# Adaptive-norm decoder layer: convolution, attention, retention, short convolution, and squared-ReLU feed-forward

A Trainium2 kernel in Tile, and a series of changes to it. Each change is traced through the code, then its result is given.

The kernel runs one decoder layer over 1024 prompt tokens and eight samples of eight tokens, feature-major, in three column chunks `CH`. Every product with a `w_in`, `w_out`, `w_ff1` or `w_ff2` weight is split into `hi` and `lo` parts of type `F32R` and summed by three matmuls per step into one of four `mm` PSUM banks, while most other products rotate over four `pm` banks. The tile `M` first holds the input and then, row pair by row pair, the results of the four mixers: retention, attention, long convolution and short convolution. The long convolution's taps are queued as closures in `background` and issued by `pump` between projections; the output projection and a squared-ReLU feed-forward follow in `x1`. Tile dependencies order the engines, and a tag's slot passes on once every access to its earlier tile has finished.

## The inputs

The reference program's inputs, by name, type and shape:

~~~text
x_prompt: float32 [1, 1024, 1024]
x_sample: float32 [8, 8, 1024]
c_prompt: float32 [1, 1024]
c_sample: float32 [8, 1024]
state_ret: float32 [1, 8, 4, 64, 64]
cache_swa_k: float32 [1, 8, 128, 2, 64]
cache_swa_v: float32 [1, 8, 128, 2, 64]
state_conf: float32 [1, 8, 30, 256]
state_sconv: float32 [1, 8, 2, 256]
ada_w: float32 [1, 1024, 6144]
ada_b: float32 [1, 6144]
norm1_g: float32 [1, 1024]
norm2_g: float32 [1, 1024]
w_in: float32 [1, 1024, 2816]
q_norm_g: float32 [1, 64]
k_norm_g: float32 [1, 64]
attn_sinks: float32 [1, 4]
conf_dw: float32 [1, 31, 256]
conf_ln_g: float32 [1, 256]
conf_ln_b: float32 [1, 256]
sconv_dw: float32 [1, 3, 256]
w_out: float32 [1, 1024, 1024]
w_ff1: float32 [1, 1024, 4096]
w_ff2: float32 [1, 4096, 1024]
~~~

## The kernel

This version passes the check below.

~~~python
from contextlib import ExitStack
import numpy as np
import concourse.bass as bass
import concourse.tile as tile
from concourse import mybir
from concourse._compat import with_exitstack
F32 = mybir.dt.float32
F32R = mybir.dt.float32r
AF = mybir.ActivationFunctionType
ALU = mybir.AluOpType
AX = mybir.AxisListType
PSUM = bass.MemoryType.PSUM
P = 128
D = 1024
NT = 1088
SEQ = 1024
NB = 8
NS = 8
FF = 4096
EPS = 1e-6
CH = [(0, 384), (384, 384), (768, 320)]
PROMPT = [384, 384, 256]
G = 4
NEG = -1.0e30
MA, MB, MC, MD = 0, 2, 4, 6
IN_BLOCKS = (
    ["cb0", "ca0", "cb1", "ca1", "ak", "av", "aq0", "aq1"]
    + ["rq0", "rq1", "rk0", "rk1", "sc0", "sh0", "rv0", "rv1", "sc1", "sh1", "rg0", "rg1", "sb0", "sb1"]
)
def in_columns():
    start = {"rq": 0, "rk": 256, "rv": 512, "rg": 768, "ak": 1280, "av": 1408, "ca": 1536, "cb": 1792,
             "sb": 2048, "sc": 2304, "sh": 2560}
    cols = []
    for b in IN_BLOCKS:
        if b.startswith("aq"):
            g = int(b[2])
            for kv in range(2):
                s = 1024 + (kv * 2 + g) * 64
                cols += range(s, s + 64)
        else:
            s = start[b[:2]] + (128 * int(b[2]) if len(b) == 3 else 0)
            cols += range(s, s + 128)
    return np.array(cols)
def mixed_rows():
    rows = list(range(256))
    for g in range(2):
        for kv in range(2):
            s = 256 + (kv * 2 + g) * 64
            rows += range(s, s + 64)
    return np.array(rows + list(range(512, 1024)))
def pack(parts):
    at, where = 0, {}
    for name, a in parts:
        where[name] = (at, a.shape[1])
        at += a.shape[1]
    out = np.zeros((P, at), np.float32)
    for name, a in parts:
        s, n = where[name]
        out[: a.shape[0], s : s + n] = a
    return out, where
def shape_constants():
    f = np.float64
    heads = np.arange(4, dtype=f)
    logg = np.log1p(-np.exp2(-5.0 - heads))
    slope = np.exp2(-8.0 * (heads + 1.0) / 4)
    j, i = np.arange(P, dtype=f)[:, None], np.arange(P, dtype=f)[None, :]
    def decay(n, lg):
        d = np.arange(n, dtype=f)[None, :] - np.arange(n, dtype=f)[:, None]
        return np.where(d >= 0, np.exp(np.maximum(d, 0) * lg), 0.0) * 0.125
    rmask = np.stack([np.stack([decay(P, logg[2 * pr + hh]) for pr in range(2)], 1) for hh in range(2)], 1)
    smask = np.zeros((64, 2, 2, 64))
    for hh in range(2):
        for pr in range(2):
            for b in range(NB):
                smask[b * 8 : b * 8 + 8, hh, pr, b * 8 : b * 8 + 8] = decay(8, logg[2 * pr + hh])
    def qdec(n, reps):
        out = np.zeros((P, 2, n * reps))
        for hh in range(2):
            for pr in range(2):
                out[hh * 64 : hh * 64 + 64, pr] = np.tile(np.exp((np.arange(n) + 1.0) * logg[2 * pr + hh]), reps)
        return out
    kdec = np.exp((P - 1.0 - np.arange(P))[:, None] * logg[None]) * 0.125
    kdec_s = np.tile(np.exp((7.0 - np.arange(8))[:, None] * logg[None]), (NB, 1)) * 0.125
    cdec = np.zeros((P, 2))
    cdec_s = np.zeros((P, 2))
    for hh in range(2):
        for pr in range(2):
            cdec[hh * 64 : hh * 64 + 64, pr] = np.exp(P * logg[2 * pr + hh])
            cdec_s[hh * 64 : hh * 64 + 64, pr] = np.exp(8 * logg[2 * pr + hh])
    own = np.zeros((64, NB))
    for b in range(NB):
        own[b * 8 : b * 8 + 8, b] = 1.0
    dist = (np.arange(P)[:, None] + P) - np.arange(2 * P)[None, :]
    ok = (dist >= 0) & (dist <= P)
    bias = np.stack([np.where(ok, -slope[h] * dist, NEG) for h in range(4)], 1)
    dist = (np.arange(8)[:, None] + P) - np.arange(P + 8)[None, :]
    ok = (dist >= 0) & (dist <= P)
    bias_s = np.stack([np.where(ok, -slope[h] * dist, NEG) for h in range(4)], 0).reshape(32, P + 8)
    bias_s = np.tile(bias_s, (4, 1))
    blocks = np.kron(np.eye(2), np.ones((64, 64))) / 64.0
    first = [("ident", np.eye(P)), ("ones", np.full((P, P), 1.0 / D)), ("bd", blocks), ("cen", np.eye(P) - blocks)]
    mix = [("kdec", kdec), ("kdec_s", kdec_s), ("cdec", cdec), ("cdec_s", cdec_s), ("own", own)]
    attn = [("bias", bias.reshape(P, -1)), ("bias_s", bias_s)]
    ret = [
        ("rmask", rmask.reshape(P, -1)), ("smask", smask.reshape(64, -1)),
        ("qdec", qdec(P, 1).reshape(P, -1)), ("qdec_s", qdec(8, NB).reshape(P, -1)),
    ]
    f32 = lambda parts: [(n, np.asarray(a, np.float32)) for n, a in parts]
    return f32(first), f32(mix), f32(attn), f32(ret)
OUT_ORDER = (4, 5, 2, 3, 6, 7, 0, 1)
@with_exitstack
def decoder_step(ctx: ExitStack, tc: tile.TileContext, A, O, where):
    nc = tc.nc
    PE, ACT, DVE, POOL = nc.tensor, nc.scalar, nc.vector, nc.gpsimd
    cp = ctx.enter_context(tc.tile_pool(name="cp", bufs=1))
    hp = ctx.enter_context(tc.tile_pool(name="hp", bufs=2))
    wp = ctx.enter_context(tc.tile_pool(name="wp", bufs=3))
    pp = ctx.enter_context(tc.tile_pool(name="pp", bufs=1, space=PSUM))
    serial = [0]
    def nm(s):
        serial[0] += 1
        return f"{s}_{serial[0]}"
    def view(t, which, name, rows=P):
        s, n = where[which][name]
        return t[:rows, s : s + n]
    group = {"load": None, "users": []}
    after = mybir.DependencyInfo(mybir.DependencyClass.NoSync, mybir.DependencyReason.DATA)
    def table(name):
        load = ACT.preload_act_table_set(name)
        for n in group["users"]:
            tc.add_manual_dep(load.ins, n, after, reason="table")
        group["load"], group["users"] = load, []
    def act(out, in_, func, **kw):
        i = ACT.activation(out, in_, func, **kw)
        tc.add_manual_dep(i.ins, group["load"].ins.name, after, reason="table")
        group["users"].append(i.ins.name)
    cfirst = cp.tile([P, A["cfirst"].shape[1]], F32, tag="cfirst", name="cfirst")
    ACT.dma_start(cfirst, A["cfirst"])
    first = lambda n: view(cfirst, "cfirst", n)
    ident, ones, bd, cen = first("ident"), first("ones"), first("bd"), first("cen")
    g1, g2, ada_b = first("g1"), first("g2"), first("ada_b")
    eps = cp.tile([P, 2], F32, tag="eps", name="eps")
    DVE.memset(eps[:, 0:1], EPS)
    DVE.memset(eps[:, 1:2], EPS / 4)
    mod = cp.tile([P, 48, 9], F32, tag="mod", name="mod")
    a1 = cp.tile([P, 8, 9], F32, tag="a1", name="a1")
    a2 = cp.tile([P, 8, 9], F32, tag="a2", name="a2")
    turn = {"mm": 0, "pm": 0}
    def bank(kind, n=4):
        turn[kind] += 1
        return pp.tile([P, 512], F32, tag=f"{kind}{turn[kind] % n}", name=nm(kind))
    def mm_psum(w):
        return bank("mm")[:, :w]
    def misc_psum():
        return bank("pm")
    def weight(src, lo_engine):
        raw = wp.tile([P, 1024], F32, tag="w", name=nm("w"), bufs=2)
        nc.sync.dma_start(raw, src)
        return raw, lo_engine
    def weight_split(raw, lo_engine):
        hi = wp.tile([P, 1024], F32R, tag="wh", name=nm("wh"), bufs=2)
        lo = wp.tile([P, 1024], F32R, tag="wl", name=nm("wl"), bufs=2)
        ACT.copy(hi, raw)
        lo_engine.tensor_tensor(out=lo, in0=raw, in1=hi, op=ALU.subtract)
        return hi, lo
    def product(ps, hi, lo, act, ks, w0=lambda n: n * P):
        n = len(ks)
        for x, k in enumerate(ks):
            ah, al = act(k)
            wh, wl = hi[:, w0(x) : w0(x) + P], lo[:, w0(x) : w0(x) + P]
            PE.matmul(ps, wh, ah, start=x == 0, stop=False)
            PE.matmul(ps, wh, al, start=False, stop=False)
            PE.matmul(ps, wl, ah, start=False, stop=x == n - 1)
    def act_tiles():
        return [[[hp.tile([P, 4, CH[c][1]], F32R, tag=f"{p}{c}", name=nm(f"{p}{c}")) for p in ("hi", "lo")]
                 for half in range(2)] for c in range(3)]
    def act_of(tiles, c):
        return lambda k: (tiles[c][k // 4][0][:, k % 4, :], tiles[c][k // 4][1][:, k % 4, :])
    def rstd(ps, w, r, t, e=0):
        ev = EPS if e == 0 else EPS / 4
        act(r, ps, AF.Ln, bias=eps[:, e : e + 1])
        act(r, r, AF.Exp, scale=-0.5)
        DVE.scalar_tensor_tensor(t, ps, ev, r, ALU.add, ALU.mult)
        DVE.scalar_tensor_tensor(t, t, -0.5, r, ALU.mult, ALU.mult)
        DVE.scalar_tensor_tensor(r, t, 1.5, r, ALU.add, ALU.mult)
    def modulated(tiles, c, k, src, r, a, b, t):
        hi, lo = tiles[c][k // 4]
        hi, lo = hi[:, k % 4, :], lo[:, k % 4, :]
        w = PROMPT[c]
        DVE.scalar_tensor_tensor(t[:, :w], src[:, :w], a[:, k, 0:1], r[:, :w], ALU.mult, ALU.mult)
        if k % 2:
            ACT.activation(t[:, :w], t[:, :w], AF.Identity, bias=b[:, k, 0:1])
            ACT.copy(hi[:, :w], t[:, :w])
            POOL.tensor_tensor(out=lo[:, :w], in0=t[:, :w], in1=hi[:, :w], op=ALU.subtract)
        else:
            ACT.activation(hi[:, :w], t[:, :w], AF.Identity, bias=b[:, k, 0:1])
            DVE.scalar_tensor_tensor(lo[:, :w], t[:, :w], b[:, k, 0:1], hi[:, :w], ALU.add, ALU.subtract)
        if c == 2:
            sv = t[:, w : w + 64]
            s3 = sv.rearrange("p (b q) -> p b q", b=NB)
            POOL.tensor_tensor(out=sv, in0=src[:, w : w + 64], in1=r[:, w : w + 64], op=ALU.mult)
            POOL.tensor_tensor(out=s3, in0=s3, in1=a[:, k, 1:9].unsqueeze(2).to_broadcast([P, NB, NS]), op=ALU.mult)
            POOL.tensor_tensor(out=s3, in0=s3, in1=b[:, k, 1:9].unsqueeze(2).to_broadcast([P, NB, NS]), op=ALU.add)
            ACT.copy(hi[:, w : w + 64], sv)
            POOL.tensor_tensor(out=lo[:, w : w + 64], in0=sv, in1=hi[:, w : w + 64], op=ALU.subtract)
    with ExitStack() as gctx:
        gp = gctx.enter_context(tc.tile_pool(name="gp", bufs=1))
        M = gp.tile([P, 8, NT], F32, tag="M", name="M")
        cm = gp.tile([P, A["cmix"].shape[1]], F32, tag="cmix", name="cmix")
        ca = gp.tile([P, A["cattn"].shape[1]], F32, tag="cm", name="cattn")
        def tmp(w=384):
            return gp.tile([P, 384], F32, tag="tmp", name=nm("tmp"), bufs=4)[:, :w]
        ct = first("ct").rearrange("p (k n) -> p k n", k=8)
        sc = cp.tile([P, 8, 32], F32, tag="sc", name="sc")
        POOL.memset(sc, 0.0)
        table("silu_and_others")
        act(sc[:, :, 0:9], ct, AF.Silu)
        def ada_finish(s, ps):
            flat = gp.tile([P, 2056], F32, tag="ws", name=nm("adaf"), bufs=2)[:, :512]
            ACT.copy(flat, ps)
            pt = misc_psum()
            for j in range(4):
                PE.transpose(pt[:, j * P : (j + 1) * P], flat[:, j * P : (j + 1) * P], ident)
            src = pt.rearrange("p (j g n) -> p g j n", j=4, g=4)[:, :, :, 0:9]
            dst = mod[:, s * 16 : (s + 1) * 16, :].rearrange("p (g j) n -> p g j n", g=4)
            b = ada_b[:, s * 16 : (s + 1) * 16].rearrange("p (g j) -> p g j", g=4)
            DVE.tensor_tensor(out=dst, in0=src, in1=b.unsqueeze(3).to_broadcast([P, 4, 4, 9]), op=ALU.add)
        def ada_k(ps, stage_of, k):
            for g in range(4):
                PE.matmul(ps[32 * g : 32 * g + 32, :], sc[:, k, :], stage_of(g), start=k == 0, stop=k == 7,
                          tile_position=(0, 32 * g))
        xT = A["xT"]
        nc.sync.dma_start(M[:, :, 0:384], xT[:, :, 0:384])
        ps_ada = misc_psum()
        slots = [(c, p) for c in range(3) for p in ("hi", "lo")]
        for k in range(8):
            st = []
            for half in range(2):
                c, p = slots[(2 * k + half) % 6]
                t = hp.tile([P, 1024], F32, tag=f"{p}{c}", name=nm("ada0"))
                nc.sync.dma_start(t, A["ada_w"][0, k, half])
                st.append(t)
            ada_k(ps_ada, lambda g: st[g // 2][:, (g % 2) * 512 : (g % 2 + 1) * 512], k)
        loaded = {}
        def fetch(i):
            if i < len(IN_BLOCKS) and i not in loaded:
                loaded[i] = weight(A["w_in"][i], POOL)
        fetch(0)
        fetch(1)
        for c in (1, 2):
            c0, w = CH[c]
            nc.sync.dma_start(M[:, :, c0 : c0 + w], xT[:, :, c0 : c0 + w])
        table("natural_log_exp_and_others")
        r1 = []
        r1_all = gp.tile([P, NT], F32, tag="t1", name="r1")
        for c, (c0, w) in enumerate(CH):
            ps = mm_psum(w)
            for k in range(8):
                q = tmp(w)
                ACT.activation(q, M[:, k, c0 : c0 + w], AF.Square)
                PE.matmul(ps, ones, q, start=k == 0, stop=k == 7)
            r = r1_all[:, c0 : c0 + w]
            rstd(ps, w, r, tmp(w))
            r1.append(r)
        ada_finish(0, ps_ada)
        DVE.scalar_tensor_tensor(a1, mod[:, 8:16, :], 1.0, g1.unsqueeze(2).to_broadcast([P, 8, 9]), ALU.add, ALU.mult)
        nc.sync.dma_start(cm, A["cmix"])
        nc.sync.dma_start(ca, A["cattn"])
        cmv = lambda n, rows=P: view(cm, "cmix", n, rows)
        st_conf, st_sc = A["st_conf"], A["st_sconv"]
        h = act_tiles()
        for c, (c0, w) in enumerate(CH):
            for k in range(8):
                modulated(h, c, k, M[:, k, c0 : c0 + w], r1[c], a1, mod[:, 0:8, :], tmp(w))
        def project(names, evac):
            idx = [IN_BLOCKS.index(n) for n in names]
            ws = []
            for i in idx:
                fetch(i)
                ws.append(weight_split(*loaded[i]))
            for c, (c0, w) in enumerate(CH):
                for n, (hi, lo) in zip(names, ws):
                    ps = mm_psum(w)
                    product(ps, hi, lo, act_of(h, c), range(8))
                    evac(n, c, c0, w, ps)
        background = []
        def pump(n):
            for _ in range(min(n, len(background))):
                background.pop(0)()
        def ada_later(s):
            ps = misc_psum()
            for k in range(8):
                t = gp.tile([P, 2056], F32, tag="ws", name=nm("ada"), bufs=2)
                for half in range(2):
                    nc.sync.dma_start(t[:, half * 1024 : (half + 1) * 1024], A["ada_w"][s, k, half])
                ada_k(ps, lambda g: t[:, g * 512 : (g + 1) * 512], k)
            ada_finish(s, ps)
        glu = [gp.tile([P, 30 + SEQ + NB * 38], F32, tag=f"glu{j}", name=f"glu{j}") for j in range(2)]
        glu_s = [g[:, 30 + SEQ :].rearrange("p (b t) -> p b t", b=NB) for g in glu]
        for j in range(2):
            POOL.memset(glu[j][:, 0:30], 0.0)
            nc.sync.dma_start(glu_s[j][:, :, 0:30], st_conf[:, j])
        def tokens(ap, c, w, f):
            f(ap[:, : PROMPT[c]], 0)
            if c == 2:
                f(ap[:, PROMPT[c] : w].rearrange("p (b q) -> p b q", b=NB), 1)
        def evac_c(n, c, c0, w, ps):
            j = int(n[2])
            sg = M[:, MC + j, c0 : c0 + w]
            if n.startswith("cb"):
                act(sg, ps, AF.Sigmoid)
            else:
                pw = PROMPT[c]
                DVE.tensor_tensor(out=glu[j][:, 30 + c0 : 30 + c0 + pw], in0=ps[:, :pw], in1=sg[:, :pw], op=ALU.mult)
                if c == 2:
                    b3 = lambda t: t[:, pw:w].rearrange("p (b q) -> p b q", b=NB)
                    DVE.tensor_tensor(out=glu_s[j][:, :, 30:38], in0=b3(ps), in1=b3(sg), op=ALU.mult)
        cdw = cmv("cdw").rearrange("p (j t) -> p j t", j=2)
        def conv_ops(j):
            spans = [(M[:, MC + j, s : s + 512], lambda t, s=s: glu[j][:, s + t : s + t + 512]) for s in (0, 512)]
            spans.append((M[:, MC + j, SEQ:].rearrange("p (b q) -> p b q", b=NB), lambda t: glu_s[j][:, :, t : t + 8]))
            e, ops = DVE, background
            for t in range(31):
                for dst, src in spans:
                    if t == 0:
                        ops.append(lambda dst=dst, src=src: e.tensor_scalar_mul(dst, src(0), cdw[:, j, 0:1]))
                    else:
                        ops.append(lambda dst=dst, src=src, t=t: e.scalar_tensor_tensor(
                            dst, src(t), cdw[:, j, t : t + 1], dst, ALU.mult, ALU.add))
        def conv_out():
            for j in range(2):
                nc.sync.dma_start(O["conf_p"][:, j], glu[j][:, SEQ : SEQ + 30])
                nc.sync.dma_start(O["conf_s"][:, j], glu_s[j][:, :, 8:38])
        def conf_silu(c):
            c0, w = CH[c]
            for j in range(2):
                y = M[:, MC + j, c0 : c0 + w]
                act(y, y, AF.Silu, bias=cmv("cln_b")[:, j : j + 1], scale=cmv("cln_g")[:, j : j + 1])
        def conf_norm(c):
            c0, w = CH[c]
            y = [M[:, MC + j, c0 : c0 + w] for j in range(2)]
            t = tmp(w)
            POOL.tensor_tensor(out=t, in0=y[0], in1=y[1], op=ALU.add)
            ps = misc_psum()[:, :w]
            PE.matmul(ps, ones, t, start=True, stop=True)
            for j in range(2):
                DVE.scalar_tensor_tensor(y[j], ps, -4.0, y[j], ALU.mult, ALU.add)
            sq = [tmp(w), tmp(w)]
            for j in range(2):
                ACT.activation(sq[j], y[j], AF.Square)
            POOL.tensor_tensor(out=sq[0], in0=sq[0], in1=sq[1], op=ALU.add)
            ps = misc_psum()[:, :w]
            PE.matmul(ps, ones, sq[0], start=True, stop=True)
            r = tmp(w)
            rstd(ps, w, r, sq[1], 1)
            for j in range(2):
                DVE.scalar_tensor_tensor(y[j], y[j], 0.5, r, ALU.mult, ALU.mult)
        kT = gp.tile([P, NT], F32, tag="t1", name="kT")
        kk = gp.tile([P, NB, P + 8], F32, tag="t2", name="kk")
        vc = gp.tile([P, NB, P], F32, tag="t3", name="vc")
        vT = gp.tile([P, NT], F32, tag="t4", name="vT")
        vtok = gp.tile([P, 8, P], F32, tag="t5", name="vtok")
        vnew = M[:8, MD, 0:1024].rearrange("p (b f) -> p b f", b=NB)
        nc.sync.dma_start(kk[:, :, 0:P], A["cache_k"])
        nc.sync.dma_start(vc, A["cache_v"])
        def head_norm(dst, ps, w, g):
            q = tmp(w)
            ACT.activation(q, ps, AF.Square)
            pv = misc_psum()[:, :w]
            PE.matmul(pv, bd, q, start=True, stop=True)
            r = tmp(w)
            rstd(pv, w, r, q)
            DVE.scalar_tensor_tensor(dst, ps, g, r, ALU.mult, ALU.mult)
        def evac_ab(n, c, c0, w, ps):
            if n == "av":
                ACT.copy(vT[:, c0 : c0 + w], ps)
                return
            if n == "ak":
                head_norm(kT[:, c0 : c0 + w], ps, w, cmv("kg"))
                if c == 2:
                    POOL.tensor_copy(kk[:, :, P:], kT[:, SEQ:].rearrange("p (b q) -> p b q", b=NB))
                return
            head_norm(M[:, MB + int(n[2]), c0 : c0 + w], ps, w, cmv("qg"))
        def values():
            for q in range(2):
                pt = misc_psum()
                for j in range(4):
                    n = 4 * q + j
                    PE.transpose(pt[:, j * P : (j + 1) * P], vT[:, n * P : (n + 1) * P], ident)
                ACT.copy(vtok[:, 4 * q : 4 * q + 4, :], pt.rearrange("p (a b) -> p a b", a=4))
            for q in range(2):
                pt = misc_psum()
                for j in range(4):
                    b = 4 * q + j
                    PE.transpose(pt[:8, j * P : (j + 1) * P], vT[:, SEQ + b * 8 : SEQ + b * 8 + 8], ident)
                ACT.copy(vnew[:, 4 * q : 4 * q + 4, :], pt[:8].rearrange("p (a b) -> p a b", a=4))
            nc.sync.dma_start(O["k_p"], kT[:, SEQ - P : SEQ])
            nc.sync.dma_start(O["v_p"], vtok[:, 7, :])
            nc.sync.dma_start(O["k_s"], kk[:, :, 8:])
            nc.sync.dma_start(O["v_s"][0 : P - 8], vc[8:P])
            nc.sync.dma_start(O["v_s"][P - 8 :], vnew)
        bias = view(ca, "cattn", "bias").rearrange("p (h k) -> p h k", h=4)
        sinks = cmv("sinks").rearrange("p (h k) -> p h k", k=1)
        def softmax(s, small, nrow):
            DVE.tensor_reduce(out=small[:, 0:nrow], in_=s, axis=AX.X, op=ALU.max)
            DVE.tensor_scalar_mul(small[:, 4 : 4 + nrow], small[:, 0:nrow], -1.0)
            for a in range(nrow):
                act(s[:, a, :], s[:, a, :], AF.Exp, bias=small[:, 4 + a : 5 + a], accum_out=small[:, 8 + a : 9 + a])
            DVE.reciprocal(small[:, 12 : 12 + nrow], small[:, 8 : 8 + nrow])
        def attend(n):
            lo = 0 if n else P
            nk = 2 * P - lo
            k0 = max(n - 1, 0) * P
            ws = gp.tile([P, 2056], F32, tag="ws", name=nm("ws"), bufs=2)
            small = gp.tile([P, 16], F32, tag="small", name=nm("small"), bufs=2)
            s = ws[:, 0:1028].rearrange("p (h k) -> p h k", h=4)
            pT = ws[:, 1028:2052].rearrange("p (v b g q) -> p v b g q", v=2, b=2, g=2)
            pss = [misc_psum().rearrange("p (g k) -> p g k", g=2) for kv in range(2)]
            for g in range(2):
                for kv in range(2):
                    PE.matmul(pss[kv][:, g, :nk], M[kv * 64 : kv * 64 + 64, MB + g, n * P : (n + 1) * P],
                              kT[kv * 64 : kv * 64 + 64, k0 : k0 + nk], start=True, stop=True)
            POOL.tensor_copy(s[:, :, 256:257], sinks)
            for kv in range(2):
                DVE.scalar_tensor_tensor(s[:, 2 * kv : 2 * kv + 2, lo:256], pss[kv][:, :, :nk], 0.125,
                                         bias[:, 2 * kv : 2 * kv + 2, lo:], ALU.mult, ALU.add)
            softmax(s[:, :, lo:], small, 4)
            p = s[:, :, lo:256]
            DVE.tensor_tensor(out=p, in0=p, in1=small[:, 12:16].unsqueeze(2).to_broadcast([P, 4, nk]), op=ALU.mult)
            kbs = range(2) if n else range(1, 2)
            for kv in range(2):
                pt = misc_psum().rearrange("p (b g q) -> p b g q", b=2, g=2)
                for b in kbs:
                    for g in range(2):
                        PE.transpose(pt[:, b, g, :], s[:, 2 * kv + g, b * P : (b + 1) * P], ident)
                ACT.copy(pT[:, kv, kbs[0] :], pt[:, kbs[0] :])
            po = misc_psum()[:, 0:256]
            for b in kbs:
                for kv in range(2):
                    PE.matmul(po[kv * 64 : kv * 64 + 64, :], vtok[:, n - 1 + b, kv * 64 : kv * 64 + 64],
                              pT[:, kv, b].rearrange("p g q -> p (g q)"), start=b == kbs[0], stop=b == 1)
            ACT.copy(M[:, MB : MB + 2, n * P : (n + 1) * P], po.rearrange("p (g q) -> p g q", g=2))
        def attend_sample():
            qz = M[:, MD + 1, 0:256].rearrange("p (b r) -> p b r", b=NB)
            POOL.memset(qz, 0.0)
            for g in range(2):
                for kv in range(2):
                    r = slice(kv * 64, kv * 64 + 64)
                    POOL.tensor_copy(qz[r, :, kv * 16 + g * 8 : kv * 16 + g * 8 + 8],
                                     M[r, MB + g, SEQ:].rearrange("p (b q) -> p b q", b=NB))
            for q in range(2):
                po = misc_psum()[:, 0:128].rearrange("p (b r) -> p b r", b=4)
                ws = gp.tile([P, 2056], F32, tag="ws", name=nm("ws"), bufs=2)
                small = gp.tile([P, 16], F32, tag="small", name=nm("small"), bufs=2)
                s = ws[:, 0:137].unsqueeze(1)
                ps = misc_psum()[:, 0:136]
                for j in range(4):
                    PE.matmul(ps[32 * j : 32 * j + 32, :], qz[:, 4 * q + j, :], kk[:, 4 * q + j, :], start=True, stop=True,
                              tile_position=(0, 32 * j))
                POOL.tensor_copy(s[:, 0, 136:137], cmv("sinks_s"))
                DVE.scalar_tensor_tensor(s[:, 0, 0:136], ps, 0.125, view(ca, "cattn", "bias_s"), ALU.mult, ALU.add)
                softmax(s, small, 1)
                DVE.tensor_scalar_mul(s[:, 0, 0:136], s[:, 0, 0:136], small[:, 12:13])
                pt = misc_psum()
                PE.transpose(pt[:, 0:P], s[:, 0, 0:P], ident)
                PE.transpose(pt[:8, P : 2 * P], s[:, 0, P : P + 8], ident)
                pT = ws[:, 256:512]
                ACT.copy(pT[:, 0:P], pt[:, 0:P])
                ACT.copy(pT[:8, P:], pt[:8, P : 2 * P])
                for j in range(4):
                    b = 4 * q + j
                    PE.matmul(po[:, j, :], vc[:, b, :], pT[:, 32 * j : 32 * j + 32], start=True, stop=False)
                    PE.matmul(po[:, j, :], vnew[:, b, :], pT[:8, P + 32 * j : P + 32 * j + 32], start=False, stop=True)
                for kv in range(2):
                    r = slice(kv * 64, kv * 64 + 64)
                    for g in range(2):
                        t0 = SEQ + 32 * q
                        DVE.tensor_copy(M[r, MB + g, t0 : t0 + 32].rearrange("p (b q) -> p b q", b=4),
                                        po[r, :, kv * 16 + g * 8 : kv * 16 + g * 8 + 8])
        ret = {}
        def ret_begin():
            ret["k"] = [gp.tile([P, NT], F32, tag=f"t{t}", name=f"rk{j}") for j, t in ((0, 2), (1, 4))]
            ret["v"] = [gp.tile([P, NT], F32, tag=f"t{t}", name=f"rv{j}") for j, t in ((0, 1), (1, 5))]
            ret["s_in"] = gp.tile([P, NB, 2, 64], F32, tag="t3", name="s_in")
            nc.sync.dma_start(ret["s_in"], A["st_ret"])
            cr = gp.tile([P, A["cret"].shape[1]], F32, tag="cm", name="cret")
            nc.sync.dma_start(cr, A["cret"])
            crv = lambda n, rows=P: view(cr, "cret", n, rows)
            ret["rmask"] = crv("rmask").rearrange("p (h j i) -> p h j i", h=2, j=2)
            ret["smask"] = crv("smask", 64).rearrange("p (h j i) -> p h j i", h=2, j=2)
            ret["qdec"] = crv("qdec").rearrange("p (j i) -> p j i", j=2)
            ret["qdec_s"] = crv("qdec_s").rearrange("p (j i) -> p j i", j=2)
        def evac_r(n, c, c0, w, ps):
            j = int(n[2])
            if n.startswith("rq"):
                ACT.copy(M[:, MA + j, c0 : c0 + w], ps)
            else:
                ACT.copy(ret[n[1]][j][:, c0 : c0 + w], ps)
        def ret_chunk(n):
            sample = n == 8
            t0, w = (SEQ, 64) if sample else (n * P, P)
            k, v = ret["k"], ret["v"]
            rows = slice(0, w)
            pt = misc_psum()[:w, :].rearrange("p (a j f) -> p a j f", a=2, j=2)
            for j in range(2):
                PE.transpose(pt[:, 0, j, :], k[j][:, t0 : t0 + w], ident)
                PE.transpose(pt[:, 1, j, :], v[j][:, t0 : t0 + w], ident)
            ws = gp.tile([P, 2056], F32, tag="ws", name=nm("ws"), bufs=2)
            kv = ws[:, 0:512].rearrange("p (a f) -> p a f", a=2)
            kd = cmv("kdec_s" if sample else "kdec")[rows]
            DVE.tensor_tensor(out=kv[rows, 0].rearrange("p (h d) -> p h d", h=4),
                              in0=pt[:, 0].rearrange("p j (h d) -> p (j h) d", h=2),
                              in1=kd.unsqueeze(2).to_broadcast([w, 4, 64]), op=ALU.mult)
            ACT.copy(kv[rows, 1], pt[:, 1].rearrange("p j f -> p (j f)"))
            q = M[:, MA : MA + 2, t0 : t0 + w]
            qd = ws[:, 512 : 512 + 2 * w].rearrange("p (j i) -> p j i", j=2)
            if n:
                POOL.tensor_tensor(out=qd, in0=q, in1=ret["qdec_s" if sample else "qdec"], op=ALU.mult)
            aT = []
            pa = [misc_psum()[:w, 0 : 2 * w].rearrange("p (j i) -> p j i", j=2) for hh in range(2)]
            for j in range(2):
                for hh in range(2):
                    r = slice(hh * 64, hh * 64 + 64)
                    PE.matmul(pa[hh][:, j, :], k[j][r, t0 : t0 + w], M[r, MA + j, t0 : t0 + w], start=True, stop=True)
            for hh in range(2):
                a = ws[rows, 768 + 2 * w * hh : 768 + 2 * w * (hh + 1)].rearrange("p (j i) -> p j i", j=2)
                DVE.tensor_tensor(out=a, in0=pa[hh], in1=ret["smask" if sample else "rmask"][:, hh], op=ALU.mult)
                aT.append(a)
            po = misc_psum()[:, 0 : 2 * w].rearrange("p (j i) -> p j i", j=2)
            pi = misc_psum()[:, 0 : 2 * w].rearrange("p (j i) -> p j i", j=2) if sample else None
            s_in = ret["s_in"] if sample else ret.get("s")
            for j in range(2):
                for hh in range(2):
                    r = slice(hh * 64, hh * 64 + 64)
                    c0 = j * P + hh * 64
                    PE.matmul(po[r, j, :], kv[rows, 1, c0 : c0 + 64], aT[hh][:, j, :], start=True, stop=n == 0 or sample)
                if sample:
                    for b in range(NB):
                        for hh in range(2):
                            r = slice(hh * 64, hh * 64 + 64)
                            PE.matmul(pi[r, j, 8 * b : 8 * b + 8], s_in[r, b, j, :], qd[r, j, 8 * b : 8 * b + 8],
                                      start=True, stop=True)
                elif n:
                    for hh in range(2):
                        r = slice(hh * 64, hh * 64 + 64)
                        PE.matmul(po[r, j, :], s_in[r, j, :], qd[r, j, :], start=False, stop=True)
            if sample:
                for j in range(2):
                    pS = misc_psum().rearrange("p (b e) -> p b e", b=NB)
                    for hh in range(2):
                        c0 = j * P + hh * 64
                        vm = ws[:64, 1024 + 512 * hh : 1536 + 512 * hh].rearrange("p (b e) -> p b e", b=NB)
                        POOL.tensor_tensor(out=vm, in0=kv[rows, 1, c0 : c0 + 64].unsqueeze(1).to_broadcast([64, NB, 64]),
                                           in1=cmv("own", 64).unsqueeze(2).to_broadcast([64, NB, 64]), op=ALU.mult)
                        PE.matmul(pS[hh * 64 : hh * 64 + 64].rearrange("p b e -> p (b e)"), kv[rows, 0, c0 : c0 + 64],
                                  vm.rearrange("p b e -> p (b e)"), start=True, stop=True)
                    DVE.scalar_tensor_tensor(s_in[:, :, j, :], s_in[:, :, j, :], cmv("cdec_s")[:, j : j + 1], pS,
                                             ALU.mult, ALU.add)
                nc.sync.dma_start(O["ret_s"], s_in)
            else:
                pS = misc_psum()[:, 0:P].rearrange("p (j e) -> p j e", j=2)
                for j in range(2):
                    for hh in range(2):
                        c0 = j * P + hh * 64
                        PE.matmul(pS[hh * 64 : hh * 64 + 64, j, :], kv[:, 0, c0 : c0 + 64], kv[:, 1, c0 : c0 + 64],
                                  start=True, stop=True)
                s = gp.tile([P, 2, 64], F32, tag="s", name=nm("s"), bufs=2)
                if n == 0:
                    DVE.tensor_copy(s, pS)
                else:
                    for j in range(2):
                        DVE.scalar_tensor_tensor(s[:, j, :], s_in[:, j, :], cmv("cdec")[:, j : j + 1], pS[:, j, :],
                                                 ALU.mult, ALU.add)
                ret["s"] = s
                if n == 7:
                    nc.sync.dma_start(O["ret_p"], s)
            ACT.copy(q, po)
            if sample:
                DVE.tensor_tensor(out=q, in0=pi, in1=q, op=ALU.add)
        def ret_norm(c):
            c0, w = CH[c]
            for j in range(2):
                o = M[:, MA + j, c0 : c0 + w]
                ps = misc_psum()[:, :w]
                PE.matmul(ps, cen, o, start=True, stop=True)
                sq = tmp(w)
                ACT.activation(sq, ps, AF.Square)
                ACT.copy(o, ps)
                pv = misc_psum()[:, :w]
                PE.matmul(pv, bd, sq, start=True, stop=True)
                r = tmp(w)
                rstd(pv, w, r, sq)
                POOL.tensor_tensor(out=r, in0=r, in1=gate[j][:, c0 : c0 + w], op=ALU.mult)
                DVE.tensor_tensor(out=o, in0=o, in1=r, op=ALU.mult)
        sdw = cmv("sdw").rearrange("p (j t) -> p j t", j=2)
        sg = {}
        def short_begin():
            for j in range(2):
                u = gp.tile([P, 2 + SEQ + NB * 10], F32, tag=f"u{j}", name=f"u{j}")
                us = u[:, 2 + SEQ :].rearrange("p (b t) -> p b t", b=NB)
                POOL.memset(u[:, 0:2], 0.0)
                nc.sync.dma_start(us[:, :, 0:2], st_sc[:, j])
                sg[j] = (u, us)
        def evac_s(n, c, c0, w, ps):
            j = int(n[2])
            y = M[:, MD + j, c0 : c0 + w]
            if n.startswith("sc"):
                ACT.copy(y, ps)
                return
            u, us = sg[j]
            pw = PROMPT[c]
            DVE.tensor_tensor(out=u[:, 2 + c0 : 2 + c0 + pw], in0=ps[:, :pw], in1=y[:, :pw], op=ALU.mult)
            spans = [(y[:, :pw], lambda t: u[:, c0 + t : c0 + t + pw])]
            if c == 2:
                b3 = lambda t: t[:, pw:w].rearrange("p (b q) -> p b q", b=NB)
                DVE.tensor_tensor(out=us[:, :, 2:10], in0=b3(ps), in1=b3(y), op=ALU.mult)
                spans.append((b3(y), lambda t: us[:, :, t : t + 8]))
                nc.sync.dma_start(O["sconv_p"][:, j], u[:, SEQ : SEQ + 2])
                nc.sync.dma_start(O["sconv_s"][:, j], us[:, :, 8:10])
            for dst, src in spans:
                DVE.tensor_scalar_mul(dst, src(0), sdw[:, j, 0:1])
                for t in range(1, 3):
                    DVE.scalar_tensor_tensor(dst, src(t), sdw[:, j, t : t + 1], dst, ALU.mult, ALU.add)
        table("sigmoid_and_others")
        project(["cb0", "ca0"], evac_c)
        conv_ops(0)
        for i in range(2, 4):
            fetch(i)
        ada_later(1)
        project(["cb1", "ca1"], evac_c)
        conv_ops(1)
        conv_out()
        pump(12)
        ada_later(2)
        table("natural_log_exp_and_others")
        for n in ("ak", "av", "aq0", "aq1"):
            project([n], evac_ab)
            pump(10)
        DVE.scalar_tensor_tensor(a2, mod[:, 32:40, :], 1.0, g2.unsqueeze(2).to_broadcast([P, 8, 9]), ALU.add, ALU.mult)
        values()
        attend_sample()
        for n in range(8):
            attend(n)
        ret_begin()
        short_begin()
        for n in ("rq0", "rq1", "rk0", "rk1"):
            project([n], evac_r)
            pump(12)
        project(["sc0"], evac_s)
        project(["sh0"], evac_s)
        pump(12)
        for n in ("rv0", "rv1"):
            project([n], evac_r)
            pump(12)
        pump(200)
        for c in range(3):
            conf_norm(c)
        table("silu_and_others")
        for c in range(3):
            conf_silu(c)
        for n in range(9):
            ret_chunk(n)
        project(["sc1"], evac_s)
        project(["sh1"], evac_s)
        gate = [gp.tile([P, NT], F32, tag=f"glu{j}", name=f"gate{j}") for j in range(2)]
        def evac_g(n, c, c0, w, ps):
            act(gate[int(n[2])][:, c0 : c0 + w], ps, AF.Silu)
        for j in range(2):
            project([f"rg{j}"], evac_g)
        table("natural_log_exp_and_others")
        for c in range(3):
            ret_norm(c)
        mix = act_tiles()
        def split_mixed(k, c):
            c0, w = CH[c]
            hi, lo = act_of(mix, c)(k)
            src = M[:, k, c0 : c0 + w]
            ACT.copy(hi, src)
            DVE.tensor_tensor(out=lo, in0=src, in1=hi, op=ALU.subtract)
        def evac_sb(n, c, c0, w, ps):
            j = int(n[2])
            y = M[:, MD + j, c0 : c0 + w]
            DVE.tensor_tensor(out=y, in0=ps, in1=y, op=ALU.mult)
        project(["sb0", "sb1"], evac_sb)
        for c in range(3):
            for k in OUT_ORDER:
                split_mixed(k, c)
    with ExitStack() as fctx:
        xp = fctx.enter_context(tc.tile_pool(name="xp", bufs=1))
        x1 = xp.tile([P, 8, NT], F32, tag="x1", name="x1")
        def add_gated(dst, ps, c, gate, src, t):
            pw = PROMPT[c]
            DVE.scalar_tensor_tensor(dst[:, :pw], ps[:, :pw], gate[:, 0:1], src[:, :pw], ALU.mult, ALU.add)
            if c == 2:
                b3 = lambda a: a[:, pw : pw + 64].rearrange("p (b q) -> p b q", b=NB)
                DVE.tensor_tensor(out=b3(t), in0=b3(ps), in1=gate[:, 1:9].unsqueeze(2).to_broadcast([P, NB, NS]),
                                  op=ALU.mult)
                DVE.tensor_tensor(out=dst[:, pw : pw + 64], in0=t[:, pw : pw + 64], in1=src[:, pw : pw + 64], op=ALU.add)
        with ExitStack() as octx:
            op = octx.enter_context(tc.tile_pool(name="op", bufs=1))
            ssq = [op.tile([P, CH[c][1]], F32, tag=f"ssq{c}", name=f"ssq{c}") for c in range(3)]
            r2 = [op.tile([P, CH[c][1]], F32, tag=f"r2{c}", name=f"r2{c}") for c in range(3)]
            def tmp2(w):
                return op.tile([P, 384], F32, tag="tmp2", name=nm("tmp2"), bufs=4)[:, :w]
            done = [0, 0, 0]
            def out_blocks(ms):
                ws = [weight_split(*weight(A["w_out"][m], DVE)) for m in ms]
                for c, (c0, w) in enumerate(CH):
                    for m, (hi, lo) in zip(ms, ws):
                        xs = op.tile([P, 384], F32, tag="xs", name=nm("xs"), bufs=4)[:, :w]
                        nc.sync.dma_start(xs, A["xT"][:, m, c0 : c0 + w])
                        ps = mm_psum(w)
                        product(ps, hi, lo, act_of(mix, c), OUT_ORDER)
                        dst = x1[:, m, c0 : c0 + w]
                        add_gated(dst, ps, c, mod[:, 16 + m, :], xs, tmp2(w))
                        if done[c] == 0:
                            ACT.activation(ssq[c], dst, AF.Square)
                        else:
                            q = tmp2(w)
                            ACT.activation(q, dst, AF.Square)
                            POOL.tensor_tensor(out=ssq[c], in0=ssq[c], in1=q, op=ALU.add)
                        done[c] += 1
            for m in range(6):
                out_blocks([m])
            out_blocks([6, 7])
            h2 = act_tiles()
            for c, (c0, w) in enumerate(CH):
                ps = misc_psum()[:, :w]
                PE.matmul(ps, ones, ssq[c], start=True, stop=True)
                rstd(ps, w, r2[c], tmp2(w))
                for k in range(8):
                    modulated(h2, c, k, x1[:, k, c0 : c0 + w], r2[c], a2, mod[:, 24:32, :], tmp2(w))
        up = fctx.enter_context(tc.tile_pool(name="up", bufs=2))
        NG = FF // P // G
        def ff1(g):
            u = [[up.tile([P, G, CH[c][1]], F32R, tag=f"u{p}{c}", name=nm(f"u{p}{c}")) for p in ("hi", "lo")]
                 for c in range(3)]
            pairs = [(0, 1), (2,), (3,)] if g == 0 else [(b,) for b in range(G)]
            for bs in pairs:
                ws = [weight_split(*weight(A["w_ff1"][g * G + b], POOL)) for b in bs]
                for c, b, (hi, lo) in [(c, b, w) for c in range(3) for b, w in zip(bs, ws)]:
                    c0, w = CH[c]
                    ps = mm_psum(w)
                    product(ps, hi, lo, act_of(h2, c), range(8))
                    t = up.tile([P, 384], F32, tag="ut", name=nm("ut"), bufs=2)[:, :w]
                    ACT.activation(t, ps, AF.Relu)
                    uh, ul = u[c][0][:, b, :], u[c][1][:, b, :]
                    ACT.activation(uh, t, AF.Square)
                    DVE.tensor_tensor(out=t, in0=t, in1=t, op=ALU.mult)
                    DVE.tensor_tensor(out=ul, in0=t, in1=uh, op=ALU.subtract)
            return u
        def ff2(g, u, last):
            for mp in range(4):
                hi, lo = weight_split(*weight(A["w_ff2"][g, mp], POOL))
                for m2 in range(2):
                    m = 2 * mp + m2
                    for c, (c0, w) in enumerate(CH):
                        ps = mm_psum(w)
                        product(ps, hi, lo, lambda k: (u[c][0][:, k, :], u[c][1][:, k, :]), range(G),
                                lambda x: (2 * x + m2) * P)
                        dst = x1[:, m, c0 : c0 + w]
                        t = up.tile([P, 384], F32, tag="ut", name=nm("ut"), bufs=2) if c == 2 else None
                        add_gated(dst, ps, c, mod[:, 40 + m, :], dst, t)
                    if last:
                        nc.sync.dma_start(O["yT"][:, m], x1[:, m])
        u = ff1(0)
        for g in range(NG):
            nxt = ff1(g + 1) if g + 1 < NG else None
            ff2(g, u, g == NG - 1)
            u = nxt
def kernel(**inputs):
    import concourse.bacc as bacc
    from concourse.bass_utils import run_bass_kernel_spmd
    a = {k: np.asarray(v) for k, v in inputs.items()}
    c_ = np.ascontiguousarray
    def fm(x, n):
        return c_(x.T.reshape(n, P, x.shape[0]).transpose(1, 0, 2))
    def blocks(w):
        k, n = w.shape
        return c_(w.reshape(k // P, P, n // P, P).transpose(2, 1, 0, 3).reshape(n // P, P, k))
    x = np.concatenate([a["x_prompt"][0], a["x_sample"].reshape(NB * NS, D)], 0)
    cc = np.concatenate([a["c_prompt"], a["c_sample"]], 0)
    first, mixc, attn, retc = shape_constants()
    first += [
        ("g1", a["norm1_g"][0].reshape(8, P).T), ("g2", a["norm2_g"][0].reshape(8, P).T),
        ("ada_b", a["ada_b"][0].reshape(48, P).T), ("ct", fm(cc, 8).reshape(P, 72)),
    ]
    sk = a["attn_sinks"][0]
    mixc += [
        ("cdw", fm(a["conf_dw"][0], 2).reshape(P, -1)), ("sdw", fm(a["sconv_dw"][0], 2).reshape(P, -1)),
        ("cln_g", a["conf_ln_g"][0].reshape(2, P).T), ("cln_b", a["conf_ln_b"][0].reshape(2, P).T),
        ("qg", np.tile(a["q_norm_g"][0], 2)[:, None]), ("kg", np.tile(a["k_norm_g"][0], 2)[:, None]),
        ("sinks", np.tile(sk[None], (P, 1))), ("sinks_s", np.tile(np.repeat(sk, 8), 4)[:, None]),
    ]
    packed = {"cfirst": pack(first), "cmix": pack(mixc), "cattn": pack(attn), "cret": pack(retc)}
    f1, f2 = a["w_ff1"][0], a["w_ff2"][0]
    arrays = {
        "xT": fm(x, 8), **{n: p[0] for n, p in packed.items()},
        "ada_w": c_(a["ada_w"][0].reshape(8, P, 3, 2, 1024).transpose(2, 0, 3, 1, 4)),
        "w_in": blocks(a["w_in"][0][:, in_columns()]),
        "w_out": c_(blocks(a["w_out"][0][mixed_rows()]).reshape(8, P, 8, P)[:, :, OUT_ORDER].reshape(8, P, D)),
        "w_ff1": blocks(f1),
        "w_ff2": c_(f2.reshape(FF // (P * G), G, P, 4, 256).transpose(0, 3, 2, 1, 4).reshape(FF // (P * G), 4, P, G * 256)),
        "st_conf": c_(a["state_conf"][0].reshape(NB, 30, 2, P).transpose(3, 2, 0, 1)),
        "st_sconv": c_(a["state_sconv"][0].reshape(NB, 2, 2, P).transpose(3, 2, 0, 1)),
        "st_ret": c_(a["state_ret"][0].reshape(NB, 2, 2, 64, 64).transpose(2, 3, 0, 1, 4).reshape(P, NB, 2, 64)),
        "cache_k": c_(a["cache_swa_k"][0].reshape(NB, P, P).transpose(2, 0, 1)),
        "cache_v": c_(a["cache_swa_v"][0].reshape(NB, P, P).transpose(1, 0, 2)),
    }
    outs = {
        "yT": (P, 8, NT), "ret_p": (P, 2, 64), "k_p": (P, P), "v_p": (P, P), "conf_p": (P, 2, 30), "sconv_p": (P, 2, 2),
        "ret_s": (P, NB, 2, 64), "k_s": (P, NB, P), "v_s": (P, NB, P), "conf_s": (P, 2, NB, 30), "sconv_s": (P, 2, NB, 2),
    }
    nc = bacc.Bacc("TRN2", target_bir_lowering=False, num_devices=1)
    A = {n: nc.dram_tensor("in_" + n, v.shape, F32, kind="ExternalInput").ap() for n, v in arrays.items()}
    O = {n: nc.dram_tensor("out_" + n, s, F32, kind="ExternalOutput").ap() for n, s in outs.items()}
    with tile.TileContext(nc) as tc:
        decoder_step(tc, A, O, {n: p[1] for n, p in packed.items()})
    got = run_bass_kernel_spmd(nc, [{"in_" + n: v for n, v in arrays.items()}], core_ids=[0]).results[0]
    o = {n: np.asarray(got["out_" + n]) for n in outs}
    y = o["yT"].transpose(2, 1, 0).reshape(NT, D)
    return (
        c_(y[None, :SEQ]), c_(y[SEQ:].reshape(NB, NS, D)),
        c_(o["ret_p"].reshape(2, 64, 2, 64).transpose(2, 0, 1, 3).reshape(1, 1, 4, 64, 64)),
        c_(o["k_p"].T.reshape(1, 1, P, 2, 64)), c_(o["v_p"].reshape(1, 1, P, 2, 64)),
        c_(o["conf_p"].transpose(2, 1, 0).reshape(1, 1, 30, 256)), c_(o["sconv_p"].transpose(2, 1, 0).reshape(1, 1, 2, 256)),
        c_(o["ret_s"].reshape(2, 64, NB, 2, 64).transpose(2, 3, 0, 1, 4).reshape(1, NB, 4, 64, 64)),
        c_(o["k_s"].transpose(1, 2, 0).reshape(1, NB, P, 2, 64)), c_(o["v_s"].transpose(1, 0, 2).reshape(1, NB, P, 2, 64)),
        c_(o["conf_s"].transpose(2, 3, 1, 0).reshape(1, NB, 30, 256)),
        c_(o["sconv_s"].transpose(2, 3, 1, 0).reshape(1, NB, 2, 256)),
    )
~~~

## The check

Each version is built for the chip and then run in the instruction-level simulator with its race detector on. The run must end, and the outputs must be finite and agree with the reference within bounds. A version can fail by a data race (a PSUM bank conflict among them), a semaphore race, a deadlock, NaN or inf, wrong values, a read of memory that it has not written, or a refusal by the build. The simulator fills memory that was never written with NaN and refuses most reads of bytes that still belong to an earlier tile. Tile gives a tile its slot at its first write; tiles of one tag take their slots in the order in which the code first writes them, while other ready work may be reordered; a deadlock over slots is found when the kernel is built.

## Change 1, to the kernel above

~~~diff
--- before.py
+++ after.py
@@ -244,7 +244,7 @@
         loaded = {}
         def fetch(i):
             if i < len(IN_BLOCKS) and i not in loaded:
-                loaded[i] = weight(A["w_in"][i], POOL)
+                loaded[i] = weight(A["w_in"][i], DVE)
         fetch(0)
         fetch(1)
         for c in (1, 2):
@@ -283,10 +283,11 @@
                     ps = mm_psum(w)
                     product(ps, hi, lo, act_of(h, c), range(8))
                     evac(n, c, c0, w, ps)
-        background = []
+        background = [[], []]
         def pump(n):
-            for _ in range(min(n, len(background))):
-                background.pop(0)()
+            for ops in background:
+                for _ in range(min(n, len(ops))):
+                    ops.pop(0)()
         def ada_later(s):
             ps = misc_psum()
             for k in range(8):
@@ -323,9 +324,9 @@
             for t in range(31):
                 for dst, src in spans:
                     if t == 0:
-                        ops.append(lambda dst=dst, src=src: e.tensor_scalar_mul(dst, src(0), cdw[:, j, 0:1]))
+                        background[j].append(lambda dst=dst, src=src: e.tensor_scalar_mul(dst, src(0), cdw[:, j, 0:1]))
                     else:
-                        ops.append(lambda dst=dst, src=src, t=t: e.scalar_tensor_tensor(
+                        background[j].append(lambda dst=dst, src=src, t=t: e.scalar_tensor_tensor(
                             dst, src(t), cdw[:, j, t : t + 1], dst, ALU.mult, ALU.add))
         def conv_out():
             for j in range(2):
~~~

The change moves the subtraction that forms `lo` for the `w_in` weights from `POOL` to `DVE`, and splits `background` into one list per `j`, with `pump(n)` taking up to `n` entries from each. Two things are to be checked: whether every convolution closure is issued, in tap order, before `conf_norm` reads `M[:, MC + j]`, and whether the `DVE` subtractions leave the `w`, `wh` and `wl` slots free of a cyclic wait.

`conv_ops(j)` appends 31 taps times three `spans`, 93 closures, to `background[j]` with taps ascending, and `ops.pop(0)` takes the oldest. The first `pump(12)` comes after `project(["cb1", "ca1"], evac_c)`, the last writer of `glu`. Per list the calls take 12, then 40 over the four attention blocks, then 12, 12, 12 and the remaining 5, so all 93 are issued by the pump after `rk1`. Besides reading its taps from `cdw`, list `j` touches only `glu[j]` and `M[:, MC + j]`, so each accumulation keeps its tap order and precedes `conf_norm`.

Tags `w`, `wh` and `wl` have two slots each. `weight_split` holds both readers of `raw`; apart from the subtraction, which reads `hi`, the readers of `hi` and `lo` are the matmuls of the same `project`, which splits at most two blocks. When tile n+2 of a tag is first written, every access to tile n, and each `evac` that frees those matmuls' `mm` banks, is already earlier in the code. Slots follow code order within a tag, so the earliest unissued instruction never waits for a later one, and the `DVE` subtractions close no circle.

Verdict: it passes the check.

Result: the version passed the check.

## Change 2, on top of change 1

~~~diff
--- before.py
+++ after.py
@@ -188,13 +188,8 @@
         hi, lo = hi[:, k % 4, :], lo[:, k % 4, :]
         w = PROMPT[c]
         DVE.scalar_tensor_tensor(t[:, :w], src[:, :w], a[:, k, 0:1], r[:, :w], ALU.mult, ALU.mult)
-        if k % 2:
-            ACT.activation(t[:, :w], t[:, :w], AF.Identity, bias=b[:, k, 0:1])
-            ACT.copy(hi[:, :w], t[:, :w])
-            POOL.tensor_tensor(out=lo[:, :w], in0=t[:, :w], in1=hi[:, :w], op=ALU.subtract)
-        else:
-            ACT.activation(hi[:, :w], t[:, :w], AF.Identity, bias=b[:, k, 0:1])
-            DVE.scalar_tensor_tensor(lo[:, :w], t[:, :w], b[:, k, 0:1], hi[:, :w], ALU.add, ALU.subtract)
+        ACT.activation(hi[:, :w], t[:, :w], AF.Identity, bias=b[:, k, 0:1])
+        POOL.scalar_tensor_tensor(lo[:, :w], t[:, :w], b[:, k, 0:1], hi[:, :w], ALU.add, ALU.subtract)
         if c == 2:
             sv = t[:, w : w + 64]
             s3 = sv.rearrange("p (b q) -> p b q", b=NB)
@@ -320,7 +315,7 @@
         def conv_ops(j):
             spans = [(M[:, MC + j, s : s + 512], lambda t, s=s: glu[j][:, s + t : s + t + 512]) for s in (0, 512)]
             spans.append((M[:, MC + j, SEQ:].rearrange("p (b q) -> p b q", b=NB), lambda t: glu_s[j][:, :, t : t + 8]))
-            e, ops = DVE, background
+            e = (DVE, POOL)[j]
             for t in range(31):
                 for dst, src in spans:
                     if t == 0:
@@ -653,7 +648,7 @@
         for n in ("rv0", "rv1"):
             project([n], evac_r)
             pump(12)
-        pump(200)
+        pump(100)
         for c in range(3):
             conf_norm(c)
         table("silu_and_others")
~~~

The change forms `lo` in `modulated` with `POOL.scalar_tensor_tensor` for every `k`, runs the `j = 1` convolution on `POOL`, and replaces `pump(200)` by `pump(100)`. Two things are to be checked: whether `POOL` accepts `scalar_tensor_tensor` with the per-partition scalars and operand types used here, and whether both lists in `background` are empty before `conf_norm` reads `M[:, MC + j]`.

With `k` no longer tested, every call of `modulated` reaches `POOL.scalar_tensor_tensor(lo[:, :w], t[:, :w], b[:, k, 0:1], hi[:, :w], ALU.add, ALU.subtract)`. Its operands are the SBUF tensors `t` and `hi` and the column `b[:, k, 0:1]`, one value per partition. The operands are no obstacle; the instruction is. The Trainium skill's page "VectorE: DVE Perf Modes" names `scalar_tensor_tensor`, pointer scalar included, among the Vector instructions whose start partitions the compiler compares, every such call in the kernel above is on `DVE`, and the instruction runs on that engine alone. The build meets it on `POOL` at `c` = 0, `k` = 0 of the loop that fills `h` and refuses the program.

A second fault of the same kind follows: `e = (DVE, POOL)[j]` puts 30 taps times three spans, 90 calls of `e.scalar_tensor_tensor`, on `POOL` for `j` = 1. Those closures run only from the first `pump(12)`, after that loop, so the line in `modulated` is met first.

Each list holds 93 closures, and the calls through `rk1` allow 12 + 40 + 48 = 100 per list. Both are empty before `conf_norm`, but no program is built.

Verdict: the build refuses it.

Result: the version was refused by the build.

~~~text
ValueError: I-278: Engine Pool is invalid for TensorScalarPtr instruction. Must be DVE. A scalar_tensor_tensor runs only on the Vector engine (DVE), and the compiler refuses the program. Use nc.vector.scalar_tensor_tensor
  line 814, in kernel: decoder_step(tc, A, O, {n: p[1] for n, p in packed.items()})
  line 269, in decoder_step: modulated(h, c, k, M[:, k, c0 : c0 + w], r1[c], a1, mod[:, 0:8, :], tmp(w))
  line 192, in modulated: POOL.scalar_tensor_tensor(lo[:, :w], t[:, :w], b[:, k, 0:1], hi[:, :w], ALU.add, ALU.subtract)
~~~

## Change 3, to the kernel above

~~~diff
--- before.py
+++ after.py
@@ -448,8 +448,8 @@
                     r = slice(kv * 64, kv * 64 + 64)
                     POOL.tensor_copy(qz[r, :, kv * 16 + g * 8 : kv * 16 + g * 8 + 8],
                                      M[r, MB + g, SEQ:].rearrange("p (b q) -> p b q", b=NB))
+            po = misc_psum()[:, 0:256].rearrange("p (b r) -> p b r", b=NB)
             for q in range(2):
-                po = misc_psum()[:, 0:128].rearrange("p (b r) -> p b r", b=4)
                 ws = gp.tile([P, 2056], F32, tag="ws", name=nm("ws"), bufs=2)
                 small = gp.tile([P, 16], F32, tag="small", name=nm("small"), bufs=2)
                 s = ws[:, 0:137].unsqueeze(1)
@@ -469,14 +469,13 @@
                 ACT.copy(pT[:8, P:], pt[:8, P : 2 * P])
                 for j in range(4):
                     b = 4 * q + j
-                    PE.matmul(po[:, j, :], vc[:, b, :], pT[:, 32 * j : 32 * j + 32], start=True, stop=False)
-                    PE.matmul(po[:, j, :], vnew[:, b, :], pT[:8, P + 32 * j : P + 32 * j + 32], start=False, stop=True)
-                for kv in range(2):
-                    r = slice(kv * 64, kv * 64 + 64)
-                    for g in range(2):
-                        t0 = SEQ + 32 * q
-                        DVE.tensor_copy(M[r, MB + g, t0 : t0 + 32].rearrange("p (b q) -> p b q", b=4),
-                                        po[r, :, kv * 16 + g * 8 : kv * 16 + g * 8 + 8])
+                    PE.matmul(po[:, b, :], vc[:, b, :], pT[:, 32 * j : 32 * j + 32], start=True, stop=False)
+                    PE.matmul(po[:, b, :], vnew[:, b, :], pT[:8, P + 32 * j : P + 32 * j + 32], start=False, stop=True)
+            for kv in range(2):
+                r = slice(kv * 64, kv * 64 + 64)
+                for g in range(2):
+                    DVE.tensor_copy(M[r, MB + g, SEQ:].rearrange("p (b q) -> p b q", b=NB),
+                                    po[r, :, kv * 16 + g * 8 : kv * 16 + g * 8 + 8])
         ret = {}
         def ret_begin():
             ret["k"] = [gp.tile([P, NT], F32, tag=f"t{t}", name=f"rk{j}") for j, t in ((0, 2), (1, 4))]
~~~

The change allocates one `po` for all eight samples before the `q` loop of `attend_sample` and copies it into `M` once after the loop. Two things are to be checked: whether the bank tags that `misc_psum()` gives `ps` and `pt` in both iterations differ from the tag `po` holds until its last copy, and whether each `start=True` matmul into `po` leaves the other samples' finished columns intact.

`misc_psum()` is called 19 times before this `po`: 2 for the first `ada` part, 4 in `ada_later`, 9 in `head_norm`, 4 in `values`. `po` is the 20th, tag `pm0`; `ps` and `pt` of `q` = 0 are `pm1` and `pm2`; those of `q` = 1 are `pm3` and, as the 24th, `pm0` again. The pool `pp` has one slot per tag. `po` takes it at its first matmul in `q` = 0.

In `q` = 1, `PE.transpose(pt[:, 0:P], s[:, 0, 0:P], ident)` waits for that slot. `po` gives it up after the `DVE.tensor_copy` lines behind the loop. They read samples 4 to 7, so they wait for the matmuls of `q` = 1; these read `pT`, and `ACT.copy(pT[:, 0:P], pt[:, 0:P])` fills `pT` from the waiting `pt`. One slot, two tiles: the circle is closed.

The second place holds. By the Trainium skill's PSUM page a group's first matmul clears written-bits, not data, and each sample's two matmuls follow each other, so finished columns stay. Execution never gets that far.

Verdict: it deadlocks.

Result: the version deadlocked.

~~~text
DeadlockException: Deadlock detected!
Tile s_in_1773 (needed by I-1774, InstDMACopy from kernel.py::484) is waiting for a slot of tag 't3' of pool 'gp' (bufs=1); all of that tag's slots are held by vc_431.
Tile cret_1775 (needed by I-1776, InstDMACopy from kernel.py::486) is waiting for a slot of tag 'cm' of pool 'gp' (bufs=1); all of that tag's slots are held by cattn_80.
Tile pm_195_1462 (needed by I-1463, InstMatmult from kernel.py::465) is waiting for a slot of tag 'pm0' of pool 'pp' (bufs=1); all of that tag's slots are held by pm_187_1420.
Tile ws_203_1510 (needed by I-1518, InstTensorCopy from kernel.py::423) is waiting for a slot of tag 'ws' of pool 'gp' (bufs=2); all of that tag's slots are held by ws_192_1448, ws_196_1479.
[cut]
~~~

## Change 4, to the kernel above

~~~diff
--- before.py
+++ after.py
@@ -244,7 +244,7 @@
         loaded = {}
         def fetch(i):
             if i < len(IN_BLOCKS) and i not in loaded:
-                loaded[i] = weight(A["w_in"][i], POOL)
+                loaded[i] = weight(A["w_in"][i], DVE)
         fetch(0)
         fetch(1)
         for c in (1, 2):
~~~

The change passes `DVE` instead of `POOL` to `weight` in `fetch`, so that `weight_split` forms `lo` for every `w_in` block on `DVE`. Two things are to be checked: whether the `w`, `wh` and `wl` slots can always be released with the subtractions placed among the other `DVE` work, and whether `lo` still receives `raw` minus `hi` before `product` reads it.

`fetch` fills a `raw` tile of tag `w`; `w`, `wh` and `wl` have two slots each. `weight_split` holds the two readers of `raw`: `ACT.copy(hi, raw)` and the subtraction. `project` splits one or two blocks, then runs their matmuls, each `product` followed by its `evac`. So block n's tiles have had their last access in the code before block n+2 writes the same tag. A `DVE` subtraction waiting for a `wl` slot waits for matmuls of an earlier `project`, and those wait for `mm` banks freed by a still earlier `evac`. Tiles of one tag take slots in code order, so every wait points backwards and none closes.

The operands stay `in0=raw, in1=hi, op=ALU.subtract`, all in SBUF from partition 0, which meets the start-partition test the Trainium skill's VectorE page gives for `tensor_tensor`; that page also gives fp32 internal compute. `ACT` writes `hi` before `DVE` reads it, and `DVE` writes `lo` before `PE` reads it: both are tile dependencies with a semaphore, so `product` reads `raw` minus `hi`.

Verdict: it passes the check.

Result: the version passed the check.
